# A change to a kernel

A Trainium2 kernel in raw Bass. Each change is traced through the code before it is run; then its result is given, and at the end why.

## The inputs

From the reference program:

~~~python
D_MODEL = 2048
BATCH = 1
SEQ = 256
DEPTH = 2
CHUNK = 64
NORM_EPS = 1e-6
NEG_INF = -1e30
A_HEADS = 16
A_KV_HEADS = 4
A_GROUP = A_HEADS // A_KV_HEADS
A_HEAD_DIM = 64
A_WINDOW = 128
A_WIN_CHUNKS = A_WINDOW // CHUNK
A_BAND = A_WIN_CHUNKS * CHUNK
REL_BUCKETS = 32
REL_MAX_DIST = 128
B_HEADS = 8
B_KEY_DIM = 128
B_VAL_DIM = 128
B_CONV = 4
LRU_WIDTH = D_MODEL
LRU_BLOCKS = 8
LRU_BLOCK_W = LRU_WIDTH // LRU_BLOCKS
LRU_C = 8.0
LRU_CONV = 4
D_FF = 4 * D_MODEL
N_EVEN = (DEPTH + 1) // 2
N_ODD = DEPTH // 2
A_Q = A_HEADS * A_HEAD_DIM
A_KV = A_KV_HEADS * A_HEAD_DIM
B_QK = B_HEADS * B_KEY_DIM
B_V = B_HEADS * B_VAL_DIM
B_CONV_CH = 2 * B_QK + B_V
EVEN_SPLITS = (A_Q, A_KV, A_KV, B_CONV_CH, B_V, B_HEADS, B_HEADS)
EVEN_IN = sum(EVEN_SPLITS)
EVEN_MIX = A_Q + B_V
kernel_name = 'hybrid_swa_gdn_rglru_block'
~~~

The reference program's inputs, by name, type and shape:

~~~text
x: float32 [1, 256, 2048]
norm_g: float32 [2, 4, 2048]
w_in_even: float32 [1, 2048, 5648]
w_out_even: float32 [1, 2048, 2048]
attn_sinks: float32 [1, 16]
rel_bias: float32 [32, 16]
gdn_conv_w: float32 [1, 4, 3072]
gdn_a_log: float32 [1, 8]
gdn_dt_bias: float32 [1, 8]
gdn_norm_g: float32 [1, 128]
w_in_odd: float32 [1, 2048, 4096]
w_out_odd: float32 [1, 2048, 2048]
rec_conv_w: float32 [1, 4, 2048]
rec_conv_b: float32 [1, 2048]
lru_gate_w: float32 [1, 2, 8, 256, 256]
lru_gate_b: float32 [1, 2, 2048]
lru_lambda: float32 [1, 2048]
w_up: float32 [2, 2048, 8192]
w_down: float32 [2, 8192, 2048]
~~~

## The kernel

This version passes the check below. Parts that the changes do not touch are left out, as marked.

~~~python
from contextlib import ExitStack
import concourse.bass as bass
from concourse import mybir
import numpy as np
ALU = mybir.AluOpType
ACT = mybir.ActivationFunctionType
AXX = mybir.AxisListType.X
F32 = mybir.dt.float32
F32R = mybir.dt.float32r
P = 128
T = 256
D = 2048
KT = D // P
EPS = 1e-6
NEG = -1e30
HEADS_A, KV_HEADS, DH = 16, 4, 64
HEADS_B = 8
C = 128
NCH = T // C
HG = 4
FF = 4 * D
LRU_C = 8.0
PAIR = 2
BW = 512
SLOTS = 4
BT = BW // P
EVEN_ATT, EVEN_G = 3, 3
PP_IN = D // (P * PAIR)
MLP_PARTS = 2
HT = FF // P // MLP_PARTS
UP_BLOCKS = HT // BT
PP_DOWN = HT // PAIR
MLP_PAIRS = MLP_PARTS * (UP_BLOCKS * PP_IN + (D // BW) * PP_DOWN)
OA_PAIRS, OB_PAIRS = 6, 2
PAIRS_EVEN = (EVEN_ATT + 2 * EVEN_G + 2) * PP_IN + 4 * (OA_PAIRS + OB_PAIRS)
NARROW = 2 * EVEN_G + 2 + 8
PAIRS_OUT = (D // BW) * PP_IN
PAIRS_ODD = 4 * PP_IN + 4 * (2 + PP_IN)
TOTAL_PAIRS = PAIRS_EVEN + MLP_PAIRS + PAIRS_ODD + PAIRS_OUT + MLP_PAIRS
COL_G = 0
COL_CONVB = COL_G + 8 * KT
COL_GN = COL_CONVB + 4 * 24
COL_RCW = COL_GN + 1
COL_RCB = COL_RCW + 4 * KT
COL_GB = COL_RCB + KT
COL_LAM = COL_GB + 2 * KT
NCOLS = COL_LAM + KT
A_ATT = 32 * T + BT * (T + 3)
A_KSW = A_ATT + 12 * T
A_SMALL = A_KSW + 2 * T
ARENA = A_SMALL + 512
REL = 384
LEVELS = 7
K_ID, K_ONES, K_TRI = 0, P, 2 * P
K_LEV = 3 * P
NCONST = K_LEV + LEVELS * P
def t5_onehot():
    rel = np.arange(REL) - (T - 1)
    n = np.abs(rel)
    large = 8 + (np.log(np.maximum(n, 1).astype(np.float32) / np.float32(8)) / np.float32(np.log(16.0))
                 * np.float32(8)).astype(np.int32)
    b = np.where(rel > 0, 16, 0) + np.where(n < 8, n, np.minimum(large, 15))
    return (np.arange(32)[:, None] == b[None, :]).astype(np.float32)
def shape_constants():
    i = np.arange(P)
    c = np.zeros((P, NCONST), np.float32)
    c[:, K_ID:K_ID + P] = np.eye(P)
    c[:, K_ONES:K_ONES + P] = 1.0
    c[:, K_TRI:K_TRI + P] = i[:, None] <= i[None, :]
    for l in range(LEVELS):
        s = 1 << l
        j, q = i[:, None], i[None, :]
        c[:, K_LEV + l * P:K_LEV + (l + 1) * P] = (q // s == j // s + 1) & (q // (2 * s) == j // (2 * s))
    return c
def trunk(nc, x_d, stream_d, ba_d, cols_d, rows_d, rel_bias_d, const_d, onehot_d, out_d):
    bias_rows_d = nc.dram_tensor("bias_rows", (P, HEADS_A, REL), F32).ap()
    with ExitStack() as ctx:
        def sb(name, shape, dt=F32, where=ctx):
            return where.enter_context(nc.sbuf_tensor(name, shape, dt))
        sems = {}
        def S(name):
            if name not in sems:
                sems[name] = ctx.enter_context(nc.semaphore(name))
            return sems[name]
        ps = ctx.enter_context(nc.psum_tensor("ps", [P, 8, 512], F32))
# ... lines 86 to 92 left out
        con = sb("con", [P, NCONST])
        r_pre = sb("r_pre", [P, T])
# ... lines 95 to 98 left out
        def g_col(layer, which, k):
            c0 = COL_G + (layer * 4 + which) * KT
            return cols[:, c0 + k:c0 + k + 1]
# ... lines 102 to 106 left out
        def view(words, a, shape):
            names = "abcd"[:len(shape)]
            return words[:, a:a + int(np.prod(shape))].rearrange(
                "p (" + " ".join(names) + ") -> p " + " ".join(names), **dict(zip(names, shape)))
        x_words = x[:, :, :].rearrange("p k t -> p (k t)")
        low_words = lowp[:, :, :, :].rearrange("p s j t -> p (s j t)")
        def at(a, *shape):
            return view(arena, a, shape)
        CH = (NCH, HG, C)
# ... lines 116 to 137 left out
        MT = og = kb
# ... lines 139 to 153 left out
            lc = sb("lc", [P, 8, KT], where=tmp)
# ... lines 155 to 158 left out
        EARLY = KT // 2 - 2
        FIRST_SPLITS = {1: (0,), 3: (1,), 5: (2, 3)}
        def first_split(phase, b):
            return EARLY if phase in ("up00", "up10") and isinstance(b, int) and b == 0 else 0
        UPS = {"up00": 0, "up01": 1, "up10": 2, "up11": 3}
        SECOND = {"down01": 0, "down11": 1}
# ... lines 165 to 180 left out
            def __init__(self, eng, sem):
                self.eng, self.sem, self.n = eng, sem, 0
            def link(self, ins):
                ins.then_inc(self.sem, 1)
                self.n = self.n + 1
                self.eng.wait_ge(self.sem, self.n)
        def fori(eng, chain, count, per, body):
            n0 = chain.n
            with eng.Fori(0, count) as i:
                chain.n = n0 + i * per
                body(i)
            chain.n = n0 + count * per
        def rep(ap, n):
            return ap.unsqueeze(len(ap.shape)).to_broadcast(list(ap.shape) + [n])
        def tokens(ap):
            return ap.unsqueeze(1).to_broadcast([P, BT, T])
        def tiles(buf, i, n=BT):
            return buf[:, n * i:n * i + n] if isinstance(i, int) else buf[:, bass.ds(n * i, n)]
        def one(buf, i):
            return buf[:, i] if isinstance(i, int) else buf[:, bass.ds(i, 1)].rearrange("p o t -> p (o t)")
        def col(i):
            return cols[:, i:i + 1] if isinstance(i, int) else cols[:, bass.ds(i, 1)]
        def chunked(ap):
            return ap.rearrange("p h (c t) -> p c h t", c=NCH)
        def narrow(B):
            b = 4 + 2 * (B % 2)
            return ps[:, b:b + 2, :].rearrange("p b (j t) -> p (b j) t", j=2)
        def bank(b):
            return ps[:, b, :].rearrange("p (h t) -> p h t", h=HG)
        def banks(b):
            return ps[:, b:b + 2, :].rearrange("p c (h t) -> p c h t", h=HG)
        def flat(ap):
            return ap.rearrange("p c h t -> p (c h) t")
        def block_cols(ap, l, odd):
            return ap.rearrange("p h (n a s) -> p h n a s", a=2, s=1 << l)[:, :, :, odd, :]
        GDN_STEPS = 29
        GDN_AT = (1, 33)
# ... lines 218 to 223 left out
        def gdn_steps(idx, step):
            for g in range(2):
                if 0 <= idx - GDN_AT[g] < GDN_STEPS:
                    step(g, idx - GDN_AT[g])
        STATS = {"even_pre": 0, "even_post": 1, "mlp0_pre": 2, "mlp0_post": 3,
                 "odd_pre": 4, "odd_post": 5, "mlp1_pre": 6, "mlp1_post": 7}
        PRES = {"even": 0, "mlp0": 1, "odd": 2, "mlp1": 3}
        LAYER = {"even": 0, "mlp0": 0, "odd": 1, "mlp1": 1}
        WHICH = {"even": 0, "mlp0": 2, "odd": 0, "mlp1": 2}
        lam = cols[:, COL_LAM:COL_LAM + KT]
        @block.sync
        def _(sp):
            sp.dma_start(cols[:, :], cols_d).then_inc(S("cols_in"), 16)
            for i in range(SLOTS):
                sp.dma_start(x[:, 4 * i:4 * i + 4], x_d[:, 4 * i:4 * i + 4]).then_inc(S(f"x_in{i}"), 16)
                for j in ((0, 1), (2, 3), (), ())[i]:
                    sp.dma_start(raw[:, j], stream_d[j]).then_inc(S(f"raw_in{j}"), 16)
            with sp.Fori(1, TOTAL_PAIRS // SLOTS) as q:
                for i in range(SLOTS):
                    sp.wait_ge(S("lo_ready"), SLOTS * (q - 1) + i + 1)
                    sp.dma_start(raw[:, i], stream_d[bass.ds(SLOTS * q + i, 1)].rearrange("o p n -> (o p) n")
                                 ).then_inc(S(f"raw_in{i}"), 16)
            for i in range(4):
                sp.wait_ge(S("x_ready"), 3 * KT + 4 * i + 4)
                sp.dma_start(out_d[:, 4 * i:4 * i + 4], x[:, 4 * i:4 * i + 4]).then_inc(S("out_stored"), 16)
            sp.wait_ge(S("out_stored"), 64)
        @block.gpsimd
        def _(pool):
            pool.dma_start(con[:, :], const_d).then_inc(S("con_in"), 16)
            pool.dma_start(rel_sb, rel_bias_d).then_inc(S("rel_in"), 16)
            pool.dma_start(oh_sb, onehot_d).then_inc(S("rel_in"), 16)
            pool.dma_start(ba_w, ba_d).then_inc(S("ba_in"), 16)
            pool.dma_start(rows, rows_d).then_inc(S("rows_in"), 16)
            def add_squares(name):
                m = STATS[name]
                for i in (1, 2):
                    pool.wait_ge(S("squared"), 4 * m + i + 1)
                    if i > 1:
                        pool.wait_ge(S("squares_added"), 2 * m + 1)
                    nc.gpsimd.tensor_tensor(ssq[:, :, :], ssq[:, :, :], sq[:, :, :], ALU.add
                                            ).then_inc(S("squares_added"), 1)
            add_squares("even_pre")
            pool.wait_ge(S("brow_ready"), 1)
            pool.dma_start(bias_rows_d.rearrange("p h m -> h p m"),
                           brow.unsqueeze(1).to_broadcast([HEADS_A, P, REL])).then_inc(S("bias_stored"), 16)
            pool.wait_ge(S("bias_stored"), 16)
            pool.wait_ge(S("xL_ready"), KT)
            pool.wait_ge(S("squared"), 4)
            skew = bass.AP(bias_rows_d.tensor, T - 1 - C, [[HEADS_A * REL - 1, P], [REL, HEADS_A], [1, T]])
            pool.dma_start(bias, skew).then_inc(S("bias_in"), 16)
            pool.wait_ge(S("att_done"), 1)
            for j in range(2):
                pool.dma_start(ksw[DH * j:DH * j + DH, :, :], att[DH * (1 - j):DH * (1 - j) + DH, 8:10, :]
                               ).then_inc(S("ksw_in"), 16)
            for g in range(2):
                for l in range(LEVELS):
                    if l == 0:
                        pool.wait_ge(S("at_ready"), g + 1)
                    else:
                        pool.wait_ge(S("p_ready"), LEVELS * g + l)
                    if l == 1:
                        pool.wait_ge(S("xt0_ready"), g + 1)
                    mask = con[:, K_LEV + l * P:K_LEV + (l + 1) * P].unsqueeze(1).to_broadcast([P, 2 * HG, C])
                    nc.gpsimd.tensor_tensor(flat(MT), flat(At), mask, ALU.mult).then_inc(S("mt_ready"), 1)
            pool.wait_ge(S("o_ready"), 2)
            pool.dma_start(x[:, :, :], x_d).then_inc(S("x_back"), 16)
            for name in list(STATS)[1:]:
                add_squares(name)
        @block.scalar
        def _(act):
            chain = Chain(act, S("act_chain"))
            ACTIVATE = nc.scalar.activation
            def split(q, i):
                s = i % SLOTS
                act.wait_ge(S(f"raw_in{s}"), 16 * (q + i // SLOTS) + 16)
                act.wait_ge(S("slots_free"), SLOTS * q + i + 1)
                ACTIVATE(wH[:, s], raw[:, s].rearrange("p (k n) -> p k n", k=PAIR), ACT.Copy
                         ).then_inc(S("hi_ready"), 1)
            def splits(q, i, a, b):
                for k in range(a, b):
                    split(q, i + SLOTS + k)
            def copy_low(q, done, B, s):
                act.wait_ge(S("slots_free"), SLOTS * q + done + SLOTS)
                ACTIVATE(lowp[:, s], ps[:, 4 * s:4 * s + 4, T:2 * T], ACT.Copy).then_inc(S("low_copied"), 1)
            def square(name, i, src):
                m = STATS[name]
                if i == 0 and m > 0:
                    act.wait_ge(S("sum_ready"), m)
                if i > 1:
                    act.wait_ge(S("squares_added"), 2 * m + i - 1)
                ACTIVATE(ssq[:, :, :] if i == 0 else sq[:, :, :], src, ACT.Square).then_inc(S("squared"), 1)
            def std(name, out, s):
                m = STATS[name]
                act.wait_ge(S("sum_ready"), m + 1)
                if name.endswith("_post") is False and m > 0:
                    pass
                ACTIVATE(out[:, :], ps[:, 4 * s + 3, 0:T], ACT.Sqrt, scale=1.0 / D, bias=eps_col
                         ).then_inc(S("std_ready"), 1)
            def operand(name, q):
                n = PRES[name]
                for k in range(KT):
                    if name == "even":
                        act.wait_ge(S(f"x_in{k // 4}"), 16)
                        act.wait_ge(S("cols_in"), 16)
                    else:
                        act.wait_ge(S("x_ready"), KT * (n - 1) + k + 1)
                    ACTIVATE(xs[:, k, 0, :], x[:, k, :], ACT.Copy, scale=g_col(LAYER[name], WHICH[name], k)
                             ).then_inc(S("xH_ready"), 1)
                    for j in FIRST_SPLITS.get(k, ()) if name == "even" else ():
                        split(0, j)
                    if k % 2 == 1 and k > 4:
                        splits(q, 0, k // 2 - 2, k // 2 - 1)
                    if k % 4 == 3:
                        square(name + "_pre", k // 4, x[:, k - 3:k + 1, :])
            act.wait_ge(S("eps_ready"), 1)
            act.wait_ge(S("brow_mm"), 1)
            ACTIVATE(brow, ps[0:HEADS_A, 7, 0:REL], ACT.Copy).then_inc(S("brow_ready"), 1)
            operand("even", 0)
            for b in range(EVEN_ATT):
                splits(2 * b, 0, EARLY if b == 0 else 0, PP_IN)
                copy_low(2 * b, PP_IN, b, b % 2)
                if b == 0:
                    std("even_pre", r_pre, 1)
                    act.wait_ge(S("col_sums"), 1)
                    ACTIVATE(r_col, ps[:, 7, T:T + NCH], ACT.Sqrt, scale=1.0 / D, bias=eps_col
                             ).then_inc(S("rcol_std"), 1)
                    act.wait_ge(S("ba_in"), 16)
                    ACTIVATE(ba_s[:, :, 0, :], ba_w, ACT.Copy).then_inc(S("baH_ready"), 1)
            def exps(kv, part):
                sc_, sm_ = sc[:, kv % 2], sm[:, kv % 2]
                if part == 0:
                    act.wait_ge(S("max_ready"), kv + 1)
                for hh in (2 * part, 2 * part + 1):
                    for c in range(NCH):
                        a, n = (0, C) if c == 0 else (C, 2 * C)
                        u = 4 * c + hh
                        ACTIVATE(sc_[:, hh, a:a + n], sc_[:, hh, a:a + n], ACT.Exp, bias=sm_[:, 1, u:u + 1],
                                 accum_out=sm_[:, 2, u:u + 1]).then_inc(S("exp_done"), 1)
                if part == 1:
                    ACTIVATE(sm_[:, 3, :], sm_[:, 4, :], ACT.Exp).then_inc(S("exp_done"), 1)
            def probs_out(kv):
                act.wait_ge(S("pt_mm"), kv + 1)
                ACTIVATE(pT, ps[:, 0:4, 0:3 * C], ACT.Copy).then_inc(S("pt_ready"), 1)
            def att_high(kv):
                act.wait_ge(S("att_o"), kv + 1)
                ACTIVATE(ms[:, 2 * kv:2 * kv + 2, 0, :], ps[:, 0:2, 0:T], ACT.Copy).then_inc(S("aH_ready"), 1)
            def silu(g, part, convs):
                act.wait_ge(S("conv_done"), convs)
                buf = qkvs[g][:, 0:8] if part == 0 else qkvs[g][:, 8:12]
                ACTIVATE(buf, buf, ACT.Silu).then_inc(S("silu_done"), 1)
            def qk_squares(g):
                if g > 0:
                    act.wait_ge(S("qk_sums"), g)
                act.wait_ge(S("silu_done"), 2 * g + 1)
                ACTIVATE(sq[:, :, :], qkvs[g][:, 0:4], ACT.Square)
                ACTIVATE(ssq[:, :, :], qkvs[g][:, 4:8], ACT.Square).then_inc(S("qk_squared"), 1)
# ... lines 380 to 466 left out
            def gate_silu(g):
                act.wait_ge(S("gate_ready"), g + 1)
                ACTIVATE(gates_[g], gates_[g], ACT.Silu).then_inc(S("gate_done"), 1)
# ... lines 470 to 484 left out
            def to_y(name, b, q, pairs, s, last):
                splits(q, 0, 0, pairs if not last else pairs - SLOTS)
                copy_low(q, pairs, 0, s)
            def out_phase(phase, name, pairs, q0, s0, squares=True, ends=False, extra={}):
                for b in range(4):
                    q = q0 + b * pairs // SLOTS
# ... lines 491 to 497 left out
                    if squares:
                        if phase in SECOND:
                            act.wait_ge(S("y_ready"), 4 * SECOND[phase] + b + 1)
                        else:
                            act.wait_ge(S("sets_free"), starts[phase][1] + b + 3)
                        square(name + "_post", b, y[:, 4 * b:4 * b + 4])
                if squares:
                    std(name + "_post", r_post, s0)
                    if not ends:
                        splits(q, 0, pairs - 1, pairs)
            def up_phase(phase, name):
                q0, B0 = starts[phase][0] // SLOTS, starts[phase][1]
                n0 = UPS[phase] * UP_BLOCKS
                def block_(b, s):
                    splits(q0 + 2 * b, 0, first_split(phase, b), PP_IN)
                    copy_low(q0 + 2 * b, PP_IN, 0, s)
                    if isinstance(b, int) and b == 0 and UPS[phase] % 2 == 0:
                        std(name + "_pre", r_pre, 1 - s)
                    act.wait_ge(S("relu_done"), n0 + b + 1)
                    ACTIVATE(tiles(hid, b)[:, :, 0, :], ev[:, :, :], ACT.Copy).then_inc(S("hidH"), 1)
                s0 = B0 % 2
                block_(0, s0)
                block_(1, 1 - s0)
                def two_(i):
                    for u in range(2):
                        block_(2 * i + 2 + u, (s0 + u) % 2)
                fori(act, chain, UP_BLOCKS // 2 - 1, 0, two_)
            def phase_args(phase):
                return starts[phase][0] // SLOTS, starts[phase][1] % 2
            for b in range(4):
# ... lines 528 to 533 left out
            def mlp(l, name, ends):
                operand(name, starts[f"up{l}0"][0] // SLOTS)
                up_phase(f"up{l}0", name)
                out_phase(f"down{l}0", name, PP_DOWN, *phase_args(f"down{l}0"), squares=False)
                up_phase(f"up{l}1", name)
                out_phase(f"down{l}1", name, PP_DOWN, *phase_args(f"down{l}1"), ends=ends)
            mlp(0, "mlp0", False)
            operand("odd", starts["odd_x"][0] // SLOTS)
            p0, B0 = starts["odd_x"]
            def xb_high(b):
                act.wait_ge(S("xb_ready"), b + 1)
                ACTIVATE(xbs[:, 4 * b:4 * b + 4, 0, :], xb[:, 4 * b:4 * b + 4], ACT.Copy).then_inc(S("xbH"), 1)
            for b in range(4):
                s = (B0 + b) % 2
                for p in range(EARLY if b == 0 else 0, PP_IN):
                    splits(0, p0 + PP_IN * b + p, 0, 1)
                    if b > 0 and p == 5:
                        xb_high(b - 1)
                    if b == 1 and p == 1:
                        act.wait_ge(S("lam_abs"), 1)
                        ACTIVATE(lc[:, 5, :], lc[:, 4, :], ACT.Exp, scale=-1.0).then_inc(S("lam_exp"), 1)
                copy_low(0, p0 + PP_IN * (b + 1), 0, s)
                if b == 0:
                    std("odd_pre", r_pre, 1 - s)
            p0, B0 = starts["odd_g"]
            def sigmoids(it, u):
                s = (B0 + 3 * it + u) % 2
                act.wait_ge(S("slots_free"), p0 + 10 * it + u + 1 + SLOTS)
                for j in range(4):
                    sig = ACTIVATE(gt[:, u, j], ps[:, 4 * s + j, 0:T], ACT.Sigmoid,
                                   bias=col(COL_GB + KT * (j // 2) + 4 * it + 2 * u + j % 2))
                sig.then_inc(S("gates_out"), 1)
            def decays(it):
                act.wait_ge(S("gates_out"), 2 * it + 3)
                for u in range(2):
                    for j in range(2):
                        c_ = lc[:, 2, 4 * it + 2 * u + j:4 * it + 2 * u + j + 1]
                        ACTIVATE(th[:, u, j], gt[:, u, j], ACT.Tanh, scale=c_)
                        ACTIVATE(av[:, u, j], gt[:, u, j], ACT.Exp, scale=c_).then_inc(S("a_ready"), 1)
                act.wait_ge(S("a_ready"), 4 * it + 4)
                ACTIVATE(qv[:, :, :, :], av[:, :, :, :], ACT.Square).then_inc(S("a_squared"), 1)
            def root(it):
                act.wait_ge(S("q_ready"), it + 1)
                ACTIVATE(qv[:, :, :, :], qv[:, :, :, :], ACT.Sqrt, scale=-1.0).then_inc(S("q_sqrt"), 1)
            def gelu(it):
                act.wait_ge(S("ge_ready"), it + 1)
                ACTIVATE(ge[:, :, :], ge[:, :, :], ACT.Gelu_apprx_tanh).then_inc(S("gelu_done"), 1)
            def hg_high(it):
                act.wait_ge(S("hg_ready"), it + 1)
                ACTIVATE(xbs[:, 4 * it:4 * it + 4, 0, :], hv[:, :, :], ACT.Copy).then_inc(S("hgH"), 1)
# ... lines 584 to 603 left out
        def _(dve):
            chain = Chain(dve, S("dve_chain"))
            link = chain.link
            V = nc.vector
# ... lines 608 to 612 left out
            def narrow_ready(B, pairs_done):
                dve.wait_ge(S("slots_free"), SLOTS + pairs_done)
            def split(q, i):
                s = i % SLOTS
                dve.wait_ge(S("hi_ready"), SLOTS * q + i + 1)
                V.tensor_tensor(wL[:, s], raw[:, s].rearrange("p (k n) -> p k n", k=PAIR), wH[:, s].bitcast(F32),
                                ALU.subtract).then_inc(S("lo_ready"), 1)
            def splits(q, i, a, b):
                for k in range(a, b):
                    split(q, i + SLOTS + k)
            def add_parts(out, B, s):
                low = B + 1 if isinstance(B, int) and B < EVEN_ATT else B + 1 - NARROW
                dve.wait_ge(S("low_copied"), low)
                V.tensor_tensor(out, ps[:, 4 * s:4 * s + 4, 0:T], lowp[:, s], ALU.add).then_inc(S("sets_free"), 1)
                dve.wait_ge(S("sets_free"), B + 3)
            def rstd(name, buf):
                dve.wait_ge(S("std_ready"), STATS[name] + 1)
                link(V.reciprocal(buf[:, :], buf[:, :]))
            def operand(name, k):
                dve.wait_ge(S("xH_ready"), KT * PRES[name] + k + 1)
                V.scalar_tensor_tensor(out=xs[:, k, 1, :], in0=x[:, k, :], scalar=g_col(LAYER[name], WHICH[name], k),
                                       in1=xs[:, k, 0, :].bitcast(F32), op0=ALU.mult, op1=ALU.subtract
                                       ).then_inc(S("xL_ready"), 1)
            def post(name, following, q):
                y_ = yE if name == "even" else y
                rstd(name + "_post", r_post)
                if following is not None:
                    splits(q, -1, 0, 1)
                for k in range(0, KT + 2, 2):
                    if k < KT:
                        link(V.tensor_tensor(y_[:, k:k + 2], y_[:, k:k + 2],
                                             r_post[:, :].unsqueeze(1).to_broadcast([P, 2, T]), ALU.mult))
                        for j in range(k, k + 2):
                            V.scalar_tensor_tensor(out=x[:, j, :], in0=y_[:, j, :],
                                                   scalar=g_col(LAYER[name], WHICH[name] + 1, j),
                                                   in1=x[:, j, :], op0=ALU.mult, op1=ALU.add
                                                   ).then_inc(S("x_ready"), 1)
                    if k > 0 and following is not None:
                        operand(following, k - 2)
                        operand(following, k - 1)
                        if k > 4:
                            splits(q, 0, k // 2 - 3, k // 2 - 2)
            def convolve(buf, out, tap_col, k0, bias_col=None, taps=range(4)):
                for tap in taps:
                    for j in range(BT):
                        w = col(tap_col(tap) + k0 + j)
                        src = buf[:, j, tap:tap + T]
                        if tap == 0 and bias_col is None:
                            last = V.tensor_scalar(out[:, j], src, w, None, ALU.mult)
                        elif tap == 0:
                            last = V.tensor_scalar(out[:, j], src, w, col(bias_col + k0 + j), ALU.mult, ALU.add)
                        else:
                            last = V.scalar_tensor_tensor(out=out[:, j], in0=src, scalar=w, in1=out[:, j],
                                                          op0=ALU.mult, op1=ALU.add)
                    if tap < 3:
                        link(last)
                return last
            def log1p(w_, z, p, e, out):
                link(V.tensor_scalar_add(w_, e, 2.0))
                link(V.reciprocal(w_, w_))
                link(V.tensor_tensor(w_, w_, e, ALU.mult))
                link(V.tensor_tensor(z, w_, w_, ALU.mult))
                link(V.tensor_scalar(p, z, 1.0 / 15, None, ALU.mult))
                for k in (13, 11, 9, 7, 5, 3):
                    link(V.scalar_tensor_tensor(out=p, in0=p, scalar=1.0 / k, in1=z, op0=ALU.add, op1=ALU.mult))
                link(V.scalar_tensor_tensor(out=p, in0=p, scalar=1.0, in1=w_, op0=ALU.add, op1=ALU.mult))
                link(V.tensor_scalar(out, p, 2.0, None, ALU.mult))
# ... lines 680 to 685 left out
            def att_block(b):
                part = att[:, 4 * b:4 * b + 4]
                add_parts(part, b, b % 2)
                if b == 0:
                    rstd("even_pre", r_pre)
                    dve.wait_ge(S("rcol_std"), 1)
                    link(V.reciprocal(r_col, r_col))
                last = V.tensor_tensor(part, part, tokens(r_pre[:, :]), ALU.mult)
                if b == EVEN_ATT - 1:
                    last.then_inc(S("att_done"), 1)
# ... lines 696 to 718 left out
            def logits(kv):
                sc_ = sc[:, kv % 2]
                hs = slice(4 * kv, 4 * kv + 4)
                dve.wait_ge(S("scores"), kv + 1)
                if kv > 1:
                    dve.wait_ge(S("pt_mm"), kv - 1)
                V.scalar_tensor_tensor(out=sc_[:, :, 0:C], in0=ps[:, 0:4, 0:C], scalar=float(DH) ** -0.5,
                                       in1=bias[:, hs, C:2 * C], op0=ALU.mult, op1=ALU.add)
                V.scalar_tensor_tensor(out=sc_[:, :, C:3 * C], in0=ps[:, 0:4, C:3 * C], scalar=float(DH) ** -0.5,
                                       in1=bias[:, hs, :], op0=ALU.mult, op1=ALU.add).then_inc(S("scores_used"), 1)
                dve.wait_ge(S("scores_used"), kv + 1)
            def maxima(kv):
                sc_, sm_ = sc[:, kv % 2], sm[:, kv % 2]
                V.reduce_max(sm_[:, 0, 0:4], sc_[:, :, 0:C], AXX)
                link(V.reduce_max(sm_[:, 0, 4:8], sc_[:, :, C:3 * C], AXX))
                sink = rows[:, 16 + 4 * kv:20 + 4 * kv].unsqueeze(1).to_broadcast([P, NCH, 4])
                v2 = lambda i: sm_[:, i, :].rearrange("p (c h) -> p c h", c=NCH)
                link(V.tensor_tensor(v2(0), v2(0), sink, ALU.max))
                link(V.tensor_scalar(sm_[:, 1, :], sm_[:, 0, :], -1.0, None, ALU.mult))
                V.tensor_tensor(v2(4), v2(1), sink, ALU.add).then_inc(S("max_ready"), 1)
            def normalise(kv):
                sc_, sm_ = sc[:, kv % 2], sm[:, kv % 2]
                dve.wait_ge(S("exp_done"), 9 * kv + 9)
                link(V.tensor_tensor(sm_[:, 5, :], sm_[:, 2, :], sm_[:, 3, :], ALU.add))
                link(V.reciprocal(sm_[:, 5, :], sm_[:, 5, :]))
                V.tensor_tensor(sc_[:, :, 0:C], sc_[:, :, 0:C], rep(sm_[:, 5, 0:4], C), ALU.mult)
                V.tensor_tensor(sc_[:, :, C:3 * C], sc_[:, :, C:3 * C], rep(sm_[:, 5, 4:8], 2 * C), ALU.mult
                                ).then_inc(S("probs"), 1)
            def att_low(kv):
                dve.wait_ge(S("aH_ready"), kv + 1)
                V.tensor_tensor(ms[:, 2 * kv:2 * kv + 2, 1, :], ps[:, 0:2, 0:T],
                                ms[:, 2 * kv:2 * kv + 2, 0, :].bitcast(F32), ALU.subtract
                                ).then_inc(S("aL_ready"), 1)
# ... lines 752 to 770 left out
            def ba_inputs():
# ... lines 772 to 781 left out
                link(V.tensor_scalar(tok[:, 7, :], tok[:, 4, :], -1.0, None, ALU.mult))
                V.tensor_tensor(tok[:, 7, :], tok[:, 7, :], tok[:, 4, :], ALU.max).then_inc(S("ba_ready"), 1)
            def decay_logs():
                dve.wait_ge(S("beta_exp"), 1)
                link(V.tensor_scalar_add(tok[:, 5, :], tok[:, 5, :], 1.0))
                link(V.reciprocal(tok[:, 5, :], tok[:, 5, :]))
                dve.wait_ge(S("alpha_exp"), 1)
                log1p(tok[:, 8, :], tok[:, 9, :], tok[:, 10, :], tok[:, 6, :], tok[:, 11, :])
                link(V.scalar_tensor_tensor(out=tok[:, 11, :], in0=tok[:, 4, :], scalar=0.0, in1=tok[:, 11, :],
                                            op0=ALU.max, op1=ALU.add))
                dve.wait_ge(S("alog_exp"), 1)
                a_pos = tok[:, 12, 0:8].unsqueeze(1).to_broadcast([P, NCH, HEADS_B])
                link(V.tensor_tensor(ch(13), ch(11), a_pos, ALU.mult))
                V.tensor_scalar(tok[:, 13, :], tok[:, 13, :], -1.0, None, ALU.mult).then_inc(S("g_ready"), 1)
            p0, B0 = starts["even_q0"]
            for p in range(EVEN_G * PP_IN):
# ... lines 798 to 888 left out
            def gate_block(g, B, pairs_done):
                narrow_ready(B, pairs_done)
                V.tensor_tensor(gates_[g], narrow(B), tokens(r_pre[:, :]), ALU.mult).then_inc(S("sets_free"), 1)
                dve.wait_ge(S("sets_free"), B + 3)
                dve.sem_inc(S("gate_ready"), 1)
            def first_out(b):
                po, Bo = starts["even_oa"]
                narrow_ready(Bo + b, po + OA_PAIRS * (b + 1))
                V.tensor_copy(yE[:, 4 * b:4 * b + 4], narrow(Bo + b)).then_inc(S("sets_free"), 1)
                dve.wait_ge(S("sets_free"), Bo + b + 3)
# ... lines 899 to 918 left out
            for b in range(4):
                splits(0, p0 + OB_PAIRS * b, 0, OB_PAIRS if b < 3 else OB_PAIRS - 1)
                narrow_ready(B0 + b, p0 + OB_PAIRS * (b + 1))
                dst = yE[:, 4 * b:4 * b + 4]
                V.tensor_tensor(dst, dst, narrow(B0 + b), ALU.add).then_inc(S("sets_free"), 1)
                dve.wait_ge(S("sets_free"), B0 + b + 3)
                dve.sem_inc(S("yE_ready"), 1)
            def out_phase(phase, pairs, part=0, before_norm=False, ends=False, extra={}):
                q0, B0 = starts[phase][0] // SLOTS, starts[phase][1]
                for b in range(4):
# ... lines 929 to 936 left out
                    if part == 1:
                        V.tensor_tensor(dst, dst, ev[:, :, :], ALU.add).then_inc(S("y_ready"), 1)
                        dve.wait_ge(S("y_ready"), 4 * SECOND[phase] + b + 1)
            def up_phase(phase, name):
                q0, B0 = starts[phase][0] // SLOTS, starts[phase][1]
                n0 = UPS[phase] * UP_BLOCKS
                def block_(b, s):
                    splits(q0 + 2 * b, 0, first_split(phase, b), PP_IN)
                    add_parts(ev[:, :, :], B0 + b, s)
                    if isinstance(b, int) and b == 0 and UPS[phase] % 2 == 0:
                        rstd(name + "_pre", r_pre)
                    link(V.tensor_tensor(ev[:, :, :], ev[:, :, :], tokens(r_pre[:, :]), ALU.mult))
                    V.scalar_tensor_tensor(out=ev[:, :, :], in0=ev[:, :, :], scalar=0.0, in1=ev[:, :, :],
                                           op0=ALU.max, op1=ALU.mult).then_inc(S("relu_done"), 1)
                    dve.wait_ge(S("hidH"), n0 + b + 1)
                    V.tensor_tensor(tiles(hid, b)[:, :, 1, :], ev[:, :, :], tiles(hid, b)[:, :, 0, :].bitcast(F32),
                                    ALU.subtract).then_inc(S("hidL"), 1)
# ... lines 954 to 956 left out
                def two_(i):
                    for u in range(2):
                        block_(2 * i + 2 + u, (s0 + u) % 2)
                fori(dve, chain, UP_BLOCKS // 2 - 1, 2, two_)
            def mlp(l, name, following):
                up_phase(f"up{l}0", name)
                out_phase(f"down{l}0", PP_DOWN)
                up_phase(f"up{l}1", name)
                out_phase(f"down{l}1", PP_DOWN, part=1, before_norm=True, ends=following is None)
                post(name, following, starts["odd_x"][0] // SLOTS)
            dve.wait_ge(S("x_back"), 16)
            post("even", "mlp0", starts["up00"][0] // SLOTS)
            mlp(0, "mlp0", "odd")
            splits(starts["odd_x"][0] // SLOTS, 0, EARLY, PP_IN)
            V.memset(zpo[:, :, 0:3], 0.0)
            link(V.tensor_scalar(lc[:, 3, :], lam, -1.0, None, ALU.mult))
            V.tensor_tensor(lc[:, 4, :], lc[:, 3, :], lam, ALU.max).then_inc(S("lam_abs"), 1)
            dve.wait_ge(S("lam_exp"), 1)
            log1p(lc[:, 2, :], lc[:, 6, :], lc[:, 7, :], lc[:, 5, :], lc[:, 4, :])
            link(V.scalar_tensor_tensor(out=lc[:, 4, :], in0=lc[:, 3, :], scalar=0.0, in1=lc[:, 4, :],
                                        op0=ALU.max, op1=ALU.add))
            link(V.tensor_scalar(lc[:, 2, :], lc[:, 4, :], -LRU_C, None, ALU.mult))
            px0, Bx0 = starts["odd_x"]
            def odd_conv(b, step):
                dst = xb[:, 4 * b:4 * b + 4]
                if step == 0:
                    add_parts(zpo[:, :, 3:3 + T], Bx0 + b, (Bx0 + b) % 2)
                    if b == 0:
                        rstd("odd_pre", r_pre)
                    link(V.tensor_tensor(zpo[:, :, 3:3 + T], zpo[:, :, 3:3 + T], tokens(r_pre[:, :]), ALU.mult))
                if step < 4:
                    last = convolve(zpo, dst, lambda tap: COL_RCW + tap * KT, 4 * b, COL_RCB, taps=[step])
                    if step == 3:
                        last.then_inc(S("xb_ready"), 1)
                else:
                    dve.wait_ge(S("xbH"), b + 1)
                    V.tensor_tensor(xbs[:, 4 * b:4 * b + 4, 1, :], dst, xbs[:, 4 * b:4 * b + 4, 0, :].bitcast(F32),
                                    ALU.subtract).then_inc(S("xbL"), 1)
            CONV_AT = {0: 0, 1: 1, 2: 2, 3: 3, 6: 4}
            for b in range(4):
                for p in range(PP_IN if b > 0 else 0):
                    if p in CONV_AT:
                        odd_conv(b - 1, CONV_AT[p])
                    splits(0, px0 + PP_IN * b + p, 0, 1)
            pg0, Bg0 = starts["odd_g"]
            def gate_branch(it):
                add_parts(ge[:, :, :], Bg0 + it, (Bg0 + 3 * it + 2) % 2)
                V.tensor_tensor(ge[:, :, :], ge[:, :, :], tokens(r_pre[:, :]), ALU.mult).then_inc(S("ge_ready"), 1)
            def gated(it):
                dve.wait_ge(S("gelu_done"), it + 1)
                V.tensor_tensor(hv[:, :, :], hv[:, :, :], ge[:, :, :], ALU.mult).then_inc(S("hg_ready"), 1)
            def hg_low(it):
                dve.wait_ge(S("hgH"), it + 1)
                V.tensor_tensor(xbs[:, 4 * it:4 * it + 4, 1, :], hv[:, :, :],
                                xbs[:, 4 * it:4 * it + 4, 0, :].bitcast(F32), ALU.subtract).then_inc(S("hgL"), 1)
            for it in range(4):
                xt = xb[:, 4 * it:4 * it + 4].rearrange("p (u j) t -> p u j t", u=2)
                for p in range(10):
# ... lines 1015 to 1026 left out
                    elif p == 4:
                        dve.wait_ge(S("a_squared"), it + 1)
                        V.scalar_tensor_tensor(out=qv[:, :, :, :], in0=qv[:, :, :, :], scalar=1.0, in1=th[:, :, :, :],
                                               op0=ALU.add, op1=ALU.mult).then_inc(S("q_ready"), 1)
                    elif p == 6:
                        dve.wait_ge(S("q_sqrt"), it + 1)
# ... lines 1033 to 1042 left out
        def _(pe):
            MM = nc.tensor.matmul
            chain = Chain(pe, S("pe_chain"))
            def pair(q, i, s, k0, operand, first, last, ready=None):
                slot = i % SLOTS
                pe.wait_ge(S("lo_ready"), SLOTS * q + i + 1)
                for kk in range(PAIR):
                    k = k0 + kk
                    if ready is not None:
                        ready(k)
                    xhl = operand[:, k] if isinstance(k, int) else operand[:, bass.ds(k, 1)].rearrange("p o a t -> p (o a) t")
                    for j in range(BT):
                        MM(ps[:, 4 * s + j, :], wH[:, slot, kk, j * P:(j + 1) * P], xhl,
                           start=first and kk == 0, stop=False)
                        mm = MM(ps[:, 4 * s + j, 0:T], wL[:, slot, kk, j * P:(j + 1) * P], xhl[:, 0, :],
                                start=False, stop=last and kk == PAIR - 1)
                mm.then_inc(S("slots_free"), 1)
            def gate_block(it, u, q, i, s, k0):
# ... lines 1061 to 1073 left out
                mm.then_inc(S("slots_free"), 1)
            def whole_block(q, i0, B, s, pairs, operand, ready=None, stat=None, k0=0):
                pe.wait_ge(S("sets_free"), B + 1)
                for p in range(pairs):
                    if stat is not None and p == pairs - 1:
                        sums(stat, 1 - s)
                    pair(q, i0 + p, s, k0 + PAIR * p, operand, p == 0, p == pairs - 1, ready)
            def sums(name, s):
                m = STATS[name]
                pe.wait_ge(S("squares_added"), 2 * m + 2)
                for j in range(BT):
                    MM(ps[:, 4 * s + 3, 0:T], ones, ssq[:, j], start=j == 0, stop=False)
                pe.wait_ge(S("squared"), 4 * m + 4)
                for j in range(BT):
                    mm = MM(ps[:, 4 * s + 3, 0:T], ones, sq[:, j], start=False, stop=j == BT - 1)
                mm.then_inc(S("sum_ready"), 1)
                for c in range(NCH) if name == "even_pre" else ():
                    for j in range(2 * BT):
                        part = (ssq, sq)[j // BT][:, j % BT, C * c:C * c + C]
                        mm = MM(ps[:, 7, T + c:T + c + 1], part, ones[:, 0:1], start=j == 0, stop=j == 2 * BT - 1)
                if name == "even_pre":
                    mm.then_inc(S("col_sums"), 1)
            def narrow_pair(p, B, k0, operand, first, last):
                slot = p % SLOTS
                if first:
                    pe.wait_ge(S("sets_free"), B + 1)
                pe.wait_ge(S("lo_ready"), p + 1)
                for kk in range(PAIR):
                    for j in range(BT):
                        out, w_ = narrow(B)[:, j], slice(j * P, (j + 1) * P)
                        xh, xl = operand[:, k0 + kk, 0, :], operand[:, k0 + kk, 1, :]
                        MM(out, wH[:, slot, kk, w_], xh, start=first and kk == 0 and j % 2 == 0, stop=False)
                        MM(out, wH[:, slot, kk, w_], xl, start=False, stop=False)
                        mm = MM(out, wL[:, slot, kk, w_], xh, start=False, stop=last and kk == PAIR - 1 and j % 2 == 1)
                mm.then_inc(S("slots_free"), 1)
            xs_ready = lambda name: (lambda k: pe.wait_ge(S("xL_ready"), KT * PRES[name] + k + 1))
            pe.wait_ge(S("rel_in"), 32)
            MM(ps[0:HEADS_A, 7, 0:REL], rel_sb, oh_sb, start=True, stop=True).then_inc(S("brow_mm"), 1)
            pe.wait_ge(S("con_in"), 16)
            whole_block(0, 0, 0, 0, PP_IN, xs, xs_ready("even"), "even_pre")
            pe.wait_ge(S("rcol_std"), 1)
            for b in range(1, EVEN_ATT):
                whole_block(2 * b, 0, b, b % 2, PP_IN, xs)
            def scores(kv):
                if kv == 0:
                    pe.wait_ge(S("ksw_in"), 32)
                    pe.wait_ge(S("vtok_ready"), 1)
                elif kv == 1:
# ... lines 1122 to 1131 left out
            def transposes(kv):
                pe.wait_ge(S("probs"), kv + 1)
                if kv < 3:
                    pe.wait_ge(S("scores_used"), kv + 2)
                else:
                    pe.wait_ge(S("aL_ready"), 3)
                for hh in range(4):
                    for j in range(3):
                        mm = nc.tensor.transpose(ps[:, hh, C * j:C * j + C], sc[:, kv % 2, hh, C * j:C * j + C], ident)
                mm.then_inc(S("pt_mm"), 1)
            def weighted(kv):
                pe.wait_ge(S("pt_ready"), kv + 1)
                for hh in range(4):
                    p0 = DH * (hh % 2)
                    o_ = ps[p0:p0 + DH, hh // 2]
                    v_ = lambda c: vtok[:, c, DH * kv:DH * kv + DH]
                    MM(o_[:, 0:C], v_(0), pT[:, hh, 0:C], start=True, stop=True)
                    MM(o_[:, C:2 * C], v_(0), pT[:, hh, C:2 * C], start=True, stop=False)
                    mm = MM(o_[:, C:2 * C], v_(1), pT[:, hh, 2 * C:3 * C], start=False, stop=True)
                mm.then_inc(S("att_o"), 1)
# ... lines 1152 to 1179 left out
            def spread(ap):
                return ap.to_broadcast([P, P])
# ... lines 1182 to 1309 left out
            def out_phase(phase, pairs, operand, ready, stat=None):
                q0, B0 = starts[phase][0] // SLOTS, starts[phase][1]
                s0 = B0 % 2
                def two_(i):
                    for u in range(2):
                        b = 2 * i + u
                        whole_block(q0 + b * (pairs // SLOTS), 0, B0 + b, (s0 + u) % 2, pairs, operand, ready)
                fori(pe, chain, 2, 0, two_)
                if stat is not None:
                    sums(stat, s0)
            def behind(phase, name, blocks):
                q0, B0 = starts[phase][0] // SLOTS, starts[phase][1]
                s0 = B0 % 2
                whole_block(q0, 0, B0, s0, PP_IN, xs, xs_ready(name), name + "_pre")
                pe.wait_ge(S("std_ready"), STATS[name + "_pre"] + 1)
                whole_block(q0 + 2, 0, B0 + 1, 1 - s0, PP_IN, xs)
                def two_(i):
                    for u in range(2):
                        b = 2 * i + 2 + u
                        whole_block(q0 + 2 * b, 0, B0 + b, (s0 + u) % 2, PP_IN, xs)
                fori(pe, chain, blocks // 2 - 1, 0, two_)
            def up_rest(phase):
                q0, B0 = starts[phase][0] // SLOTS, starts[phase][1]
                s0 = B0 % 2
                def two_(i):
                    for u in range(2):
                        b = 2 * i + u
                        whole_block(q0 + 2 * b, 0, B0 + b, (s0 + u) % 2, PP_IN, xs)
                fori(pe, chain, UP_BLOCKS // 2, 0, two_)
            def hid_ready(phase):
                return lambda k: pe.wait_ge(S("hidL"), UPS[phase] * UP_BLOCKS + k // BT + 1) if k % BT == 0 else None
            def mlp(l, name):
                behind(f"up{l}0", name, UP_BLOCKS)
                out_phase(f"down{l}0", PP_DOWN, hid, hid_ready(f"up{l}0"))
                up_rest(f"up{l}1")
                out_phase(f"down{l}1", PP_DOWN, hid, hid_ready(f"up{l}1"), name + "_post")
# ... lines 1346 to 1348 left out
            def gates(it, q, i0, sA):
                gate_block(it, 0, q, i0, sA, 4 * it)
                gate_block(it, 1, q, i0 + 1, 1 - sA, 4 * it + 2)
                pe.wait_ge(S("gates_out"), 2 * it + 2)
                whole_block(q, i0 + 2, Bg0 + it, sA, PP_IN, xs)
            def two_gates(i):
                gates(2 * i, qg0 + 5 * i, 0, Bg0 % 2)
                gates(2 * i + 1, qg0 + 5 * i, 10, (Bg0 + 1) % 2)
# ... lines 1357 to 1361 left out
def kernel(**inputs):
# ... lines 1363 to 1365 left out
    def by_tile(w):
        return w.reshape(-1, P).T
    def stream(w):
        k, n = w.shape
        return w.reshape(k // (PAIR * P), PAIR, P, n // BW, BW).transpose(3, 0, 2, 1, 4).reshape(-1, P, PAIR * BW)
# ... lines 1371 to 1373 left out
    even = np.concatenate([we[:, c:c + BW] for c in first_cols], axis=1)
# ... lines 1375 to 1380 left out
    def mlp(l):
        for h in range(MLP_PARTS):
            f = slice(h * HT * P, (h + 1) * HT * P)
            parts.append(stream(a["w_up"][l][:, f]))
            parts.append(stream(a["w_down"][l][f]))
# ... lines 1386 to 1391 left out
    arrays = {
# ... lines 1393 to 1397 left out
        "row_params": np.tile(np.concatenate([a["gdn_dt_bias"][0], a["gdn_a_log"][0], a["attn_sinks"][0]]), (P, 1)),
# ... lines 1399 to 1405 left out
    args = [nc.dram_tensor(n, v.shape, mybir.dt.from_np(v.dtype), kind="ExternalInput").ap()
            for n, v in arrays.items()]
    args.append(nc.dram_tensor("out_t", (P, KT, T), F32, kind="ExternalOutput").ap())
# ... lines 1409 to 1412 left out
~~~

## The check

Each version is built for the chip and then run in the instruction-level simulator with its race detector on. The run must end, and the outputs must be finite and agree with the reference within bounds. A version can fail by a data race, a semaphore race, a deadlock, NaN or inf, wrong values, a read of memory that it has not written, or a refusal by the build. The simulator fills memory that was never written with NaN and refuses most reads of bytes that still belong to an earlier tile.

## Change 1, to the kernel above

~~~diff
--- before.py
+++ after.py
@@ -249,9 +249,9 @@
             sp.wait_ge(S("out_stored"), 64)
         @block.gpsimd
         def _(pool):
-            pool.dma_start(con[:, :], const_d).then_inc(S("con_in"), 16)
             pool.dma_start(rel_sb, rel_bias_d).then_inc(S("rel_in"), 16)
             pool.dma_start(oh_sb, onehot_d).then_inc(S("rel_in"), 16)
+            pool.dma_start(con[:, :], const_d).then_inc(S("con_in"), 16)
             pool.dma_start(ba_w, ba_d).then_inc(S("ba_in"), 16)
             pool.dma_start(rows, rows_d).then_inc(S("rows_in"), 16)
             def add_squares(name):
@@ -336,12 +336,11 @@
                     if k % 4 == 3:
                         square(name + "_pre", k // 4, x[:, k - 3:k + 1, :])
             act.wait_ge(S("eps_ready"), 1)
+            operand("even", 0)
             act.wait_ge(S("brow_mm"), 1)
             ACTIVATE(brow, ps[0:HEADS_A, 7, 0:REL], ACT.Copy).then_inc(S("brow_ready"), 1)
-            operand("even", 0)
             for b in range(EVEN_ATT):
-                splits(2 * b, 0, EARLY if b == 0 else 0, PP_IN)
-                copy_low(2 * b, PP_IN, b, b % 2)
+                splits(2 * b, 0, EARLY if b == 0 else 0, PP_IN - 1)
                 if b == 0:
                     std("even_pre", r_pre, 1)
                     act.wait_ge(S("col_sums"), 1)
@@ -349,6 +348,8 @@
                              ).then_inc(S("rcol_std"), 1)
                     act.wait_ge(S("ba_in"), 16)
                     ACTIVATE(ba_s[:, :, 0, :], ba_w, ACT.Copy).then_inc(S("baH_ready"), 1)
+                splits(2 * b, 0, PP_IN - 1, PP_IN)
+                copy_low(2 * b, PP_IN, b, b % 2)
             def exps(kv, part):
                 sc_, sm_ = sc[:, kv % 2], sm[:, kv % 2]
                 if part == 0:
@@ -509,10 +510,11 @@
                 q0, B0 = starts[phase][0] // SLOTS, starts[phase][1]
                 n0 = UPS[phase] * UP_BLOCKS
                 def block_(b, s):
-                    splits(q0 + 2 * b, 0, first_split(phase, b), PP_IN)
-                    copy_low(q0 + 2 * b, PP_IN, 0, s)
+                    splits(q0 + 2 * b, 0, first_split(phase, b), PP_IN - 1)
                     if isinstance(b, int) and b == 0 and UPS[phase] % 2 == 0:
                         std(name + "_pre", r_pre, 1 - s)
+                    splits(q0 + 2 * b, 0, PP_IN - 1, PP_IN)
+                    copy_low(q0 + 2 * b, PP_IN, 0, s)
                     act.wait_ge(S("relu_done"), n0 + b + 1)
                     ACTIVATE(tiles(hid, b)[:, :, 0, :], ev[:, :, :], ACT.Copy).then_inc(S("hidH"), 1)
                 s0 = B0 % 2
@@ -546,6 +548,8 @@
             for b in range(4):
                 s = (B0 + b) % 2
                 for p in range(EARLY if b == 0 else 0, PP_IN):
+                    if b == 0 and p == PP_IN - 1:
+                        std("odd_pre", r_pre, 1 - s)
                     splits(0, p0 + PP_IN * b + p, 0, 1)
                     if b > 0 and p == 5:
                         xb_high(b - 1)
@@ -553,8 +557,6 @@
                         act.wait_ge(S("lam_abs"), 1)
                         ACTIVATE(lc[:, 5, :], lc[:, 4, :], ACT.Exp, scale=-1.0).then_inc(S("lam_exp"), 1)
                 copy_low(0, p0 + PP_IN * (b + 1), 0, s)
-                if b == 0:
-                    std("odd_pre", r_pre, 1 - s)
             p0, B0 = starts["odd_g"]
             def sigmoids(it, u):
                 s = (B0 + 3 * it + u) % 2
@@ -636,8 +638,6 @@
             def post(name, following, q):
                 y_ = yE if name == "even" else y
                 rstd(name + "_post", r_post)
-                if following is not None:
-                    splits(q, -1, 0, 1)
                 for k in range(0, KT + 2, 2):
                     if k < KT:
                         link(V.tensor_tensor(y_[:, k:k + 2], y_[:, k:k + 2],
@@ -650,6 +650,8 @@
                     if k > 0 and following is not None:
                         operand(following, k - 2)
                         operand(following, k - 1)
+                        if k == 2:
+                            splits(q, -1, 0, 1)
                         if k > 4:
                             splits(q, 0, k // 2 - 3, k // 2 - 2)
             def convolve(buf, out, tap_col, k0, bias_col=None, taps=range(4)):
@@ -971,11 +973,12 @@
             V.memset(zpo[:, :, 0:3], 0.0)
             link(V.tensor_scalar(lc[:, 3, :], lam, -1.0, None, ALU.mult))
             V.tensor_tensor(lc[:, 4, :], lc[:, 3, :], lam, ALU.max).then_inc(S("lam_abs"), 1)
-            dve.wait_ge(S("lam_exp"), 1)
-            log1p(lc[:, 2, :], lc[:, 6, :], lc[:, 7, :], lc[:, 5, :], lc[:, 4, :])
-            link(V.scalar_tensor_tensor(out=lc[:, 4, :], in0=lc[:, 3, :], scalar=0.0, in1=lc[:, 4, :],
-                                        op0=ALU.max, op1=ALU.add))
-            link(V.tensor_scalar(lc[:, 2, :], lc[:, 4, :], -LRU_C, None, ALU.mult))
+            def lambda_column():
+                dve.wait_ge(S("lam_exp"), 1)
+                log1p(lc[:, 2, :], lc[:, 6, :], lc[:, 7, :], lc[:, 5, :], lc[:, 4, :])
+                link(V.scalar_tensor_tensor(out=lc[:, 4, :], in0=lc[:, 3, :], scalar=0.0, in1=lc[:, 4, :],
+                                            op0=ALU.max, op1=ALU.add))
+                link(V.tensor_scalar(lc[:, 2, :], lc[:, 4, :], -LRU_C, None, ALU.mult))
             px0, Bx0 = starts["odd_x"]
             def odd_conv(b, step):
                 dst = xb[:, 4 * b:4 * b + 4]
@@ -997,6 +1000,8 @@
                 for p in range(PP_IN if b > 0 else 0):
                     if p in CONV_AT:
                         odd_conv(b - 1, CONV_AT[p])
+                    if b == 2 and p == 5:
+                        lambda_column()
                     splits(0, px0 + PP_IN * b + p, 0, 1)
             pg0, Bg0 = starts["odd_g"]
             def gate_branch(it):
@@ -1080,6 +1085,9 @@
                     pair(q, i0 + p, s, k0 + PAIR * p, operand, p == 0, p == pairs - 1, ready)
             def sums(name, s):
                 m = STATS[name]
+                if m == 0:
+                    pe.wait_ge(S("con_in"), 16)
+                    pe.wait_ge(S("brow_ready"), 1)
                 pe.wait_ge(S("squares_added"), 2 * m + 2)
                 for j in range(BT):
                     MM(ps[:, 4 * s + 3, 0:T], ones, ssq[:, j], start=j == 0, stop=False)
@@ -1109,7 +1117,6 @@
             xs_ready = lambda name: (lambda k: pe.wait_ge(S("xL_ready"), KT * PRES[name] + k + 1))
             pe.wait_ge(S("rel_in"), 32)
             MM(ps[0:HEADS_A, 7, 0:REL], rel_sb, oh_sb, start=True, stop=True).then_inc(S("brow_mm"), 1)
-            pe.wait_ge(S("con_in"), 16)
             whole_block(0, 0, 0, 0, PP_IN, xs, xs_ready("even"), "even_pre")
             pe.wait_ge(S("rcol_std"), 1)
             for b in range(1, EVEN_ATT):
~~~

### Trace

**Step 1. The diff, in order.**
- gpsimd: the `con` load goes after `rel_sb` and `oh_sb`. Semaphores `con_in`, `rel_in`.
- scalar: `operand("even", 0)` now precedes the `brow` copy out of PSUM bank 7.
- scalar, `EVEN_ATT` loop: the split for `PP_IN - 1` and `copy_low` go after `std`, the `r_col` root and the `ba_s` copy.
- scalar, `up_phase`: `std` goes before the last split and `copy_low`.
- scalar, odd_x: `std("odd_pre", ...)` goes before split p=7 of b=0.
- vector, `post`: `splits(q, -1, 0, 1)` goes after the first two operand tiles.
- vector: the `lc` arithmetic becomes `lambda_column()`, called at b=2, p=5.
- tensor, `sums`: for m=0 it waits on `con_in` 16 and `brow_ready` 1. The earlier `con_in` wait goes.

**Step 2. DMA order and `con`.** Can anything read `con` before it lands? `rel_in` reaches 32 only from its two DMAs, and the bias matmul reads only `rel_sb` and `oh_sb`. `pair` reads `wH`, `wL` and `xs`. The first printed reader is `MM(ps[:, 4 * s + 3, 0:T], ones, ...)` in `sums`, behind `pe.wait_ge(S("con_in"), 16)`. The column sums, `ident` and the later PE work follow on the same queue. The pool's masks follow `at_ready`, whose increments are left out. The printed reads are covered.

**Step 3. Does the `brow` move deadlock?** `squared` reaches 2 at tiles k=3 and k=7. The pool then makes `squares_added` 1, and square i=2 waits for exactly 1. Square i=3 waits for 2, which the pool gives after `squared` reaches 3. `add_squares` stands before the pool's `brow_ready` wait, so it is not held up. In `operand`, the split at k=5 is i=4 and waits for `slots_free` 5. The split at k=15 is i=9 and waits for `slots_free` 10, that is pairs 0 to 5 on top of the initial four. `copy_low` waits for 12 after 8 pairs, which agrees with that base. Pair 5 needs `xL_ready` 12, and those xH tiles were issued before k=15. PE asks for `brow_ready` only at p=7, so ACT reaches the `brow` copy. There is no cycle.

**Step 4. Bank 7 between the bias matmul and `sums`.** Pairs 0 to 6 of block 0 have s=0 and write banks 0 to 3. `sums("even_pre", 1)` writes bank 4*1+3 = 7. The added `brow_ready` wait puts it after ACT has read `ps[0:HEADS_A, 7, 0:REL]`. This part closes. Whether `brow` shares bytes with anything `operand` writes depends on left-out allocations.

**Step 5. The early `std` for even_pre.** ACT now runs `splits(0, 0, 6, 7)`, which is i=10 and waits for `slots_free` 11, the end of pair 6. It then runs `std("even_pre", r_pre, 1)`, whose only semaphore wait is `act.wait_ge(S("sum_ready"), m + 1)`, value 1. It reads `ps[:, 4 * s + 3, 0:T]`: bank 7, all 128 partitions, columns 0 to 255.

On PE, `mm.then_inc(S("sum_ready"), 1)` sits on the last of the eight row-sum matmuls. Directly behind it come `for c in range(NCH)` with 8 matmuls each, 16 in all, writing `ps[:, 7, T + c:T + c + 1]`: bank 7, columns 256 and 257, all partitions. Between `sum_ready` and these PE waits for nothing. `col_sums` is incremented on the last of them.

Does anything order ACT's read with those writes? `act.wait_ge(S("col_sums"), 1)` is issued after `std`, so it orders only the `r_col` read. The `slots_free` 11 wait is met by pair 6, which precedes `sums`. The removed order was `copy_low(0, 8, 0, 0)`, waiting for `slots_free` 12. That increment sits on pair 7, behind the column sums in PE order, so the old read of bank 7 came after all 16 writes. That order has gone.

**Step 6. Is a shared bank with disjoint columns a fault?** The Trainium skill's PSUM page says that a TensorE write and a ScalarE read in the same bank and 32-partition quadrant at once raise `PSUM_COLLISION`, disjoint columns included, and that the guard must be by bank and quadrant. Here all four quadrants are shared. The schedule invites the overlap: `sum_ready` releases ACT just as PE begins 16 short matmuls in the same bank. If ACT was already waiting there, its 256-column read starts during them. Nothing orders the two.

**Step 7. The other early `std` calls.** For up00 and up10, `sums` has no column part, because `NCH` is used only for "even_pre". After `sum_ready`, PE writes pair 7 into set s, while `std` reads the other set. `behind` then waits on `std_ready` before block B0+1. These are ordered. The odd_pre call sits between splits 6 and 7 and reads set 1-s; the PE calls for odd_x are left out. As for progress, split i=11 needs pair 7 done, pair 7 needs `lo_ready` for its own earlier slot, and `sums` precedes pair 7. ACT waiting for `sum_ready` cannot block PE.

**Step 8. `post`.** `splits(q, -1, 0, 1)` is split i=3. Previously it came before the first x tile, and now it comes after operand tiles 0 and 1. DVE gives `x_ready` for tiles 0 and 1, ACT gives xH, and DVE gives xL. For the printed case, ACT issued the matching high part in `out_phase` under `if not ends`, before its operand loop. ACT's k=5 split waits for pair 0 only, which uses slot 0 and xL tiles 0 and 1. The next DVE split is i=4 at k=6, so the `lo_ready` count stays in order. No hang follows.

**Step 9. `lambda_column`.** ACT issues `lam_exp` at b=1, p=1, and DVE waits for it at b=2, p=5, before split p=5. ACT's progress there needs earlier pairs, `sum_ready` and `lam_abs`, and none of these needs DVE's step at b=2, p=5, so the wait is met. `lc[:, 4]` is rewritten after `lam_exp`, hence after ACT has read it. `decays` reads `lc[:, 2]` after `gates_out`, which depends on gate pairs whose `lo_ready` comes from later DVE splits, after the linked write. The link count runs in issue order. It closes.

**Step 10. Weighing.** No deadlock, stale value or unready operand is shown by the printed lines. The fault is in the first block: ACT's `std` read of bank 7 against PE's column-sum writes to bank 7, with only `sum_ready` before both. The bytes are disjoint and the values would be right if the accesses happened not to meet, so the forecast rests on the bank rule. The expected first failure is a PSUM bank conflict reported as a race.

Verdict before the run: it fails with a data race (chance of passing: 17 in 100).

### Result

The version failed with a data race.

~~~text
PsumBankConflict: PSUM bank conflict (core 0): Activation READ(ps) and the earlier PE WRITE(ps) both use PSUM bank 7, partitions 0-31, and nothing orders them: the earlier instruction is PE instruction #131 and engine Activation is only synchronized with PE instructions through #121.
Prior Instruction I-6058 :  PE Matmult out=[dt.float32@ps_set+3841:[[4096, 128], [1, 1]]] in=[dt.float32@con_set+128:[[1280, 128], [1, 1]], dt.float32@ssq_set+384:[[1024, 128], [1, 128]]] start_tensor_calc=False stop_tensor_calc=False tile_size=(128, 128) tile_position=(0, 0) 
Current Instruction I-302 : ACT Activation wait:S[sum_ready]>=1 out=[dt.float32@r_pre_set:[[256, 128], [1, 256]]] in=[dt.float32@ps_set+3584:[[4096, 128], [1, 256]], dt.float32@eps_col_set:[[1, 128], [1, 1]], 0.00048828125, 0] func=ActivationFunctionType.Sqrt  update:S[std_ready]++1
~~~

## Trying a fix

Step 5 found this. ACT's `std` read starts at 3584 = 7*512; PE #131 writes 3841, column T + 1, ten matmuls behind #121, which carries `sum_ready`. The existing `col_sums` wait must precede `std`; no other printed `std` has column sums.

~~~diff
--- before.py
+++ after.py
@@ -343,6 +343,6 @@
                 splits(2 * b, 0, EARLY if b == 0 else 0, PP_IN - 1)
                 if b == 0:
+                    act.wait_ge(S("col_sums"), 1)
                     std("even_pre", r_pre, 1)
-                    act.wait_ge(S("col_sums"), 1)
                     ACTIVATE(r_col, ps[:, 7, T:T + NCH], ACT.Sqrt, scale=1.0 / D, bias=eps_col
                              ).then_inc(S("rcol_std"), 1)
~~~

`col_sums` sits on the last of the 16 column matmuls, so both ACT reads of bank 7 come after all of PE's writes there. PE reaches it before pair 7 and needs no later ACT split, so no cycle arises, and `rcol_std` still holds back block 1. The remaining risk is a second fault the first one hid: the `brow` copy and the `ba_s` copy moved in time, and their allocations are left out. That risk is moderate. Chance of passing: 84 in 100.

The patched version passed the check.

The run confirms that the version with the wait moved passes; it was not run on a chip. It cures the fault and keeps the early `std`, giving up only the overlap of that read with the 16 column matmuls. "must precede `std`" is too strong: an order on the last column matmul through another increment would also do. The allocations named in the forecast stay unread.

## Why change 1 failed

The deciding rule, in the message and the Trainium skill's PSUM page, is that PE and ACT must be ordered per bank and quadrant, not per byte. Before change 1, `copy_low(0, 8, 0, 0)` protected the read: it came first and waited for `slots_free` 12, given by pair 7 behind all column sums. The bytes are disjoint, but the page records `PSUM_COLLISION` and wrong read data for such overlap. A chip would be harmed whenever the accesses meet (not run).

The trace in hindsight. Step 5 decided it: it set the ACT read behind `sum_ready` against the 16 column writes to bank 7, and named `slots_free` 12 as the protection that went. Step 6 supplied the bank rule despite disjoint columns.

The patched version keeps the other moves (DMA order, `brow`, `post`, `lambda_column`), and its pass agrees with steps 2, 3, 8 and 9 in the simulator, though no run tested a move alone. Steps 2, 4 and 7 left parts open on lines left out: the `at_ready` increments, where `brow` lies, and the odd_x calls. The pass showed no fault there.

To carry over. When a PSUM read is moved, list every access by another engine to its bank in a quadrant that it reads, and check that each is ordered before the read or after it, even if the columns differ. For matmul writes that the read is to follow, as here, a wait for a semaphore on the last of them or on a later matmul does this.
